# A change to a kernel

A Trainium2 kernel in Tile. Each change is traced through the code before it is run; then its result is given, and at the end why.

## The inputs

From the reference program:

~~~python
D_MODEL = 4096
BATCH = 1
SEQ = 256
DEPTH = 1
N_BRANCHES = 2
POOL_WIDTH = D_MODEL // 2
CONV_WIDTH = D_MODEL // 2
POOL_WINDOWS = (2, 4, 8, 16)
N_POOL_GROUPS = len(POOL_WINDOWS)
POOL_GROUP_DIM = POOL_WIDTH // N_POOL_GROUPS
CONV_K = 3
NORM_EPS = 1e-6
SPLIT_SIZES = (POOL_WIDTH, POOL_WIDTH, CONV_WIDTH, CONV_WIDTH, CONV_WIDTH, CONV_WIDTH,
               N_BRANCHES * D_MODEL)
PROJ_WIDTH = sum(SPLIT_SIZES)
SPLIT_POINTS = tuple(int(v) for v in np.cumsum(SPLIT_SIZES)[:-1])
kernel_name = "hybrid_pool_shortconv_gated_merge"
_drawn_inputs = setup_inputs
def setup_inputs(seed: int = 0) -> dict:
    key = jax.random.key(seed)
    ks = jax.random.split(key, 11)
    d = D_MODEL
    x = jax.random.normal(ks[0], (BATCH, SEQ, d), jnp.float32)
    norm_w = 1.0 + 0.02 * jax.random.normal(ks[1], (DEPTH, d), jnp.float32)
    w_in = jax.random.normal(ks[2], (DEPTH, d, PROJ_WIDTH), jnp.float32) * d ** -0.5
    pool_w = jax.random.normal(ks[3], (DEPTH, N_POOL_GROUPS, POOL_GROUP_DIM, POOL_GROUP_DIM), jnp.float32) * POOL_GROUP_DIM ** -0.5
    pool_scale = 1.0 + 0.1 * jax.random.normal(ks[4], (DEPTH, POOL_WIDTH), jnp.float32)
    conv_w = jax.random.normal(ks[5], (DEPTH, CONV_K, CONV_WIDTH), jnp.float32) * CONV_K ** -0.5
    conv_b = 0.02 * jax.random.normal(ks[6], (DEPTH, CONV_WIDTH), jnp.float32)
    gate_b = 0.02 * jax.random.normal(ks[7], (DEPTH, N_BRANCHES, d), jnp.float32)
    w_branch = jax.random.normal(ks[8], (DEPTH, N_BRANCHES, POOL_WIDTH, d), jnp.float32) * POOL_WIDTH ** -0.5
    w_out = jax.random.normal(ks[9], (DEPTH, d, d), jnp.float32) * d ** -0.5
    final_norm_w = 1.0 + 0.02 * jax.random.normal(ks[10], (d,), jnp.float32)
    return {"x": x, "norm_w": norm_w, "w_in": w_in, "pool_w": pool_w,
            "pool_scale": pool_scale, "conv_w": conv_w, "conv_b": conv_b,
            "gate_b": gate_b, "w_branch": w_branch, "w_out": w_out,
            "final_norm_w": final_norm_w}
def setup_inputs(seed=0):
    import zlib
    import numpy as np
    out = dict(_drawn_inputs(seed))
    spreads = {}
    factors = {'norm_w': 3.857, 'conv_b': 40.237, 'gate_b': 8.0, 'final_norm_w': 8.125, 'pool_scale': 8.0}
    for name, (base, spread) in spreads.items():
        noise = np.random.default_rng([zlib.crc32(name.encode()), seed]).standard_normal(out[name].shape)
        drawn = base * np.exp(spread * noise) if base else spread * noise
        out[name] = __import__('jax').numpy.asarray(drawn.astype(out[name].dtype))
    for name, factor in factors.items():
        out[name] = (out[name] * factor).astype(out[name].dtype)
    return out
~~~

## The kernel

This version passes the check below. Parts that the changes do not touch are left out, as marked.

~~~python
from collections import deque
from contextlib import ExitStack
import concourse.bass as bass
import concourse.tile as tile
from concourse import mybir
from concourse._compat import with_exitstack
from concourse.masks import make_identity
F32 = mybir.dt.float32
F32R = mybir.dt.float32r
BF16 = mybir.dt.bfloat16
AF = mybir.ActivationFunctionType
ALU = mybir.AluOpType
P = 128
T = 256
D = 4096
HALF = D // 2
NU = 1024
NH = 512
EPS = 1e-6
WINDOWS = (2, 4, 8, 16)
KB = 256
ND, NS, NB = 8, 6, 2
CELLS = 15
NRAW = 3
AHEAD = 4
TICK = 6
WARM = 18
TAIL = 3
SIX5 = "PPPPPSPSPSPSPSPS"
FIRST = (0, 1, 8, 2, 9, 3, 10, 11, 4, 12, 13, 5, 14, 6, 15, 7)
OPENED = 12
SIX4 = "PPPPSPSPSPSPSPSP"
SEVEN3 = "PPPSPSPSPSPSPSPS"
EIGHT3 = "PPPSSPSPSPSSPSPS"
EIGHT = "PSPSPSPSPSPSPSPS"
NINE = "PSPSPSPSSPSPSSPS"
HOST = "PPPBPPMMPSPSSPSSPSS"
OUT3 = "PSPSPSPSPSPSSPPP"
B0 = "PPPPSPSP"
B1 = "PSPSPSPP"
B1_LAST = "PSPPSPPP"
@with_exitstack
def hybrid_block(ctx: ExitStack, tc: tile.TileContext, x, xc, prm, rows_in, w_in, pool_w, w_branch, w_out, out):
    nc = tc.nc
    xf, of = x[0], out[0]
    gate_b, final_w = rows_in[0:2], rows_in[2]
    pin = tc.keep_in_program_order
    def act(dst, src, func=AF.Copy, **kw):
        return pin(nc.scalar.activation(dst, src, func, **kw))
    def tt(dst, a, b, op):
        return pin(nc.vector.tensor_tensor(out=dst, in0=a, in1=b, op=op))
    def mul(dst, a, b):
        return tt(dst, a, b, ALU.mult)
    def add(dst, a, b):
        return tt(dst, a, b, ALU.add)
    def sub(dst, a, b):
        return tt(dst, a, b, ALU.subtract)
    def stt(dst, a, s, b, op0, op1, **kw):
        return pin(nc.vector.scalar_tensor_tensor(out=dst, in0=a, scalar=s, in1=b, op0=op0, op1=op1, **kw))
    def load(dst, src):
        return pin(nc.sync.dma_start(dst, src))
    def feed(dst, src):
        return pin(nc.scalar.dma_start(dst, src))
    def move(dst, src):
        return pin(nc.gpsimd.dma_start(dst, src))
    def gather(dst, src):
        return pin(nc.gpsimd.dma_start(dst, src, accum_op=ALU.add))
    const = ctx.enter_context(tc.tile_pool(name="const", bufs=1))
    PSUM = bass.MemoryType.PSUM
    psum = ctx.enter_context(tc.tile_pool(name="psum", bufs=1, space=PSUM))
    dram = ctx.enter_context(tc.tile_pool(name="dram", bufs=1, space=bass.MemoryType.DRAM))
    def sb(name, shape, dt=F32):
        return const.tile(shape, dt, name=name)
    arena = sb("arena", [P, (4 * ND + 7 * NS + 8 * (NB - 1)) * KB], F32R)
    ring = sb("ring", [P, CELLS, 2, NH], F32R)
    raw = sb("raw", [P, NRAW, 2 * NU])
    E = sb("E", [P, 2, NU])
    Y = sb("Y", [P, 2, NU])
    sa = sb("sa", [P, 8, P])
    ident = sb("ident", [P, P])
    par = sb("par", [P, 112])
# ... lines 82 to 85 left out
    PE_ = [[psum.tile([P, NH], F32, name=f"sums{t}{n}") for n in range(2)] for t in range(2)]
    PF = [psum.tile([P, NH], F32, name=f"shared{i}") for i in range(4)]
    gates_d = dram.tile([2, 4, P, 2, NU], F32, name="gates_d")
    g_d = dram.tile([2, P, 2, NU], F32, name="g_d")
    y_d = dram.tile([2, 2, P, 4, 2, T], F32, name="y_d")
    m_d = dram.tile([4, P, 4, 2, T], F32, name="m_d")
    o_d = dram.tile([3, P, 2, NU], F32, name="o_d")
    xrows = xf.rearrange("(t p) d -> p t d", p=P)
    def norm_col(j):
        return par[:, j:j + 1]
    def tap_col(n, b):
        return par[:, 32 + 16 * n + b:33 + 16 * n + b]
    def bias_col(b):
        return par[:, 80 + b:81 + b]
    def scale_col(b):
        return par[:, 96 + b:97 + b]
    opening = ExitStack()
    ctx.enter_context(opening)
    op = opening.enter_context(tc.tile_pool(name="opening", bufs=1))
    extra = op.tile([P, NS, 2, P], F32R, name="extra")
    bands_open = ExitStack()
    ctx.enter_context(bands_open)
    band_pool = {}
    Q3, Q5, Q6, Q7, A12, A22, A11, A21 = range(8)
    LAST = ("s", NS + NB - 1)
    ninth = {}
    last_pair = {}
    def open_last(dt):
        stack = ExitStack()
        ctx.enter_context(stack)
        pool = stack.enter_context(tc.tile_pool(name="last", bufs=1, side="right"))
        last_pair.update(stack=stack, tile=pool.tile([P, 8 * KB], dt, name="last_pair"))
    open_last(F32R)
    def place(region):
        kind, i = region
        if kind == "p":
            return 4 * KB * i, 4
        if kind == "q":
            return (4 * ND + 14 + 4 * i) * KB, 4
        if i < NS:
            return (4 * ND + 7 * i) * KB, 7
        return (4 * ND + 7 * NS + 8 * (i - NS)) * KB, 8
    class Operand:
        def __init__(self, kind, region):
            self.o, room = place(region)
            n = 4 if kind == "P" else room
            self.kind, self.region, self.n = kind, region, n
            self.ready = False
        @property
        def view(self):
            n = self.n
            if self.region == LAST:
                q = last_pair["tile"][:, 0:n * KB]
            else:
                q = arena[:, self.o:self.o + n * KB]
            return q.rearrange("p (a o c) -> p a o c", a=2, o=n)
        def standing(self, k, t):
            i = (0 if self.kind == "P" else 4) + {(1, 0): 0, (1, 1): 1, (0, 0): 2, (0, 1): 3}[k, t]
            if i == self.n:
                e = extra[:, self.region[1]]
                return e[:, 0], e[:, 1]
            return self.view[:, 0, i], self.view[:, 1, i]
        def entry(self, i):
            if self.kind == "P":
                return (ninth["tile"][:, 0, i], ninth["tile"][:, 1, i]) if i < 4 else (
                    self.view[:, 0, i - 4], self.view[:, 1, i - 4])
            return self.view[:, 0, i], self.view[:, 1, i]
    class Ring:
        def __init__(self):
            self.head, self.live = 0, set()
        def alloc(self, n):
            cells = [(self.head + i) % CELLS for i in range(n)]
            if self.live & set(cells):
                return None
            self.live |= set(cells)
            self.head = (self.head + n) % CELLS
            return cells
        def release(self, cell):
            self.live.remove(cell)
    rg = Ring()
    def runs(cells):
        at = 0
        while at < len(cells):
            n = 1
            while at + n < len(cells) and cells[at + n] == cells[at] + n:
                n += 1
            yield slice(at, at + n), slice(cells[at], cells[at] + n)
            at += n
    def highs(cells, src):
        for i, c in runs(cells):
            act(ring[:, c, 0], src[:, i])
    def lows(cells, src):
        for i, c in runs(cells):
            sub(ring[:, c, 1], src[:, i], ring[:, c, 0].bitcast(F32))
    def high(cell, a=0, b=NH):
        return ring[:, cell, 0, a:b]
    def low(cell, a=0, b=NH):
        return ring[:, cell, 1, a:b]
    def quarters(tile_):
        return tile_.rearrange("p a (b c) -> p (a b) c", c=NH)
    class Step:
        def __init__(self, unit, kind, src=None, op=None, **kw):
            self.unit, self.kind, self.src, self.op = unit, kind, src, op
            self.__dict__.update(kw)
            self.raw = None
            self.prepared = False
            self.pre, self.mid = [], []
        def first(self):
            if self.kind == "B":
                return []
            def rounded(cells):
                self.q = self.raw.rearrange("p (i c) -> p i c", i=4)
                self.cells = cells
                if self in steps[:2]:
                    for i in range(4):
                        if self is steps[0] and i == 0:
                            copy(ring[:, cells[0], 0], self.q[:, 0])
                        else:
                            highs(cells[i:i + 1], self.q[:, i:i + 1])
                else:
                    highs(cells, self.q[:, 0:len(cells)])
            return [(3 if self.kind == "S" else 4, None, rounded)]
        def rest(self):
            if self.kind == "P":
                def rests(_):
                    if self in steps[:2]:
                        for i in range(4):
                            if self is steps[0] and i % 2 == 0:
                                x_low(0, 1 - i // 2)
                            lows(self.cells[i:i + 1], self.q[:, i:i + 1])
                    else:
                        lows(self.cells, self.q)
                return [(None, None, rests)] + self.mid
            if self.kind == "S":
                def added(_):
                    q = self.q
                    add(sums[:, 0:2], q[:, 3:4].to_broadcast([P, 2, NH]), q[:, 1:3])
                    add(sums[:, 2], sums[:, 0], q[:, 2])
                    add(sums[:, 3], sums[:, 2], q[:, 0])
                    lows(self.cells, q[:, 0:3])
                def split(cells):
                    self.sum_cells = cells
                    highs(cells[0:2], sums[:, 0:2])
                    highs(cells[2:4], sums[:, 2:4])
                    lows(cells, sums)
                return [(None, None, added)] + self.mid + [(4, None, split)]
            if self.kind == "B":
                def parts(cells):
                    self.cells = cells
                    highs(cells, quarters(E))
                    lows(cells, quarters(E))
                return [(4, lambda: self.unit.flags.get("base"), parts)]
            def pooled(cells):
                self.pool_cells = cells
                q = quarters(E)[:, 2 * self.g:2 * self.g + 2]
                highs(cells, q)
                lows(cells, q)
            return [(None, None, lambda _: lows(self.cells, self.q)),
                    (2, lambda: self.unit.flags.get(f"pooled{self.g}"), pooled)]
        def groups(self):
            gs = []
            if self is steps[0]:
                for k in (1, 0):
                    for n in (1, 0):
# ... lines 250 to 282 left out
    EB = [("E", t, n) for t in range(2) for n in range(2)]
    FB = [("F", t, n) for t in range(2) for n in range(2)]
    class Join:
        slot, prepared = None, False
    class Unit:
        def __init__(self, name, src, seq, ops, epi, scaled=False, before=None, dst=None):
            self.name, self.scaled, self.before, self.epi, self.dst = name, scaled, before, epi, dst or E
            self.flags = {}
            self.urgent, self.lead = None, 2
            self.pending = deque()
            self.join = Join()
            self.cornered = False
            self.steps = []
            for kind, i in seq:
                self.steps.append(Step(self, kind, src(i), ops[i], toks=(0, 1), halves=(0, 1), final=True,
                                       closing=False))
            self.rotates, self.late = True, False
            self.main = list(self.steps)
            self.main[-1].closing = self.main[-1].kind == "S"
            self.s = any(st.kind == "S" for st in self.steps)
            self.total, self.seen = {}, {}
            for st in self.main:
                if st.kind == "P":
                    for b in EB:
                        self.total[b] = self.total.get(b, 0) + 6
                else:
                    for b in FB + EB:
                        if b != ("E", 1, 0):
                            self.total[b] = self.total.get(b, 0) + 3
        def closed(self, banks):
            return all(self.seen.get(b, 0) == self.total.get(b, 0) for b in banks)
    def bank_of(b):
        kind, t, n = b
        return PF[2 * t + n] if kind == "F" else PE_[t][n]
    def shared(i):
        return PF[i]
    def evacuate(u, t, n):
        kw = dict(scale=rin[:, t:t + 1]) if u.scaled and not u.late else {}
        act(u.dst[:, t, n * NH:(n + 1) * NH], PE_[t][n], **kw)
    CORNER = {("F", 1, 1): 0, ("F", 0, 1): 1, ("F", 0, 0): 2, ("F", 1, 0): 3}
    def copy_corners(u):
        while u.pending and u.join.slot is not None:
            b = u.pending.popleft()
            act(u.join.slot[:, CORNER[b]], bank_of(b))
    def corner_sums(u):
        copy_corners(u)
        if u.cornered or u.pending or u.join.slot is None or not u.closed(FB):
            return
        u.cornered = True
        q = u.join.slot
        add(q[:, 0], q[:, 2], q[:, 0])
        add(q[:, 3], q[:, 0], q[:, 3])
        sub(q[:, 0:2], q[:, 1:2].to_broadcast([P, 2, NH]), q[:, 0::3])
    def combine(u):
        d = u.dst
        if u.s:
            corner_sums(u)
            assert u.cornered
            q = u.join.slot.rearrange("p (n t) c -> p t n c", n=2)
            d4 = d.rearrange("p t (n c) -> p t n c", n=2)
            if u.late:
                for t in range(2):
                    gather(d4[:, t], q[:, t])
            elif u.scaled:
                for t in range(2):
                    stt(d4[:, t], q[:, t], rin[:, t:t + 1], d4[:, t], ALU.mult, ALU.add)
            else:
                add(d4, d4, q)
            u.join.prepared = True
        u.flags["base"] = True
        quiet[0] = now[0] + QUIET
        if u.urgent:
            u.urgent()
    def corners(d):
        def q(t, n):
            return d[:, t, n * NH:(n + 1) * NH]
        act(q(0, 1), shared(0))
        add(q(1, 0), q(0, 1), shared(3))
        add(q(1, 1), q(1, 0), shared(2))
        sub(d[:, :, 0:NH], shared(1).rearrange("p (o n) -> p o n", o=1).to_broadcast([P, 2, NH]),
            d[:, 1].rearrange("p (n c) -> p n c", n=2))
    def transposes(src, done):
        items = []
        for j in range(4):
            def f(j=j):
                for i in range(2):
                    for t in range(2):
                        c = (2 * j + i) * P
                        pin(nc.tensor.transpose(shared(j)[:, i * T + t * P:i * T + (t + 1) * P],
                                                src[:, t, c:c + P], ident))
                done(j)
            items.append(f)
        return items
    def pairs(items):
        return [lambda a=a, b=b: (a(), b()) for a, b in zip(items[::2], items[1::2])]
    def put(dst, src):
        for k in range(2):
            move(dst[:, :, 1 - k], src.rearrange("p (q k) t -> p q k t", k=2)[:, :, k])
    def chan(tile_):
        return tile_.rearrange("p a n -> p (a n)").rearrange("p (b t) -> p b t", t=T)
    def bankview(j):
        return shared(j).rearrange("p (b t) -> p b t", t=T)
    def gap(n):
        return [None] * n
    units = []
    x_regions = [("p", i) for i in range(ND)] + [("s", i) for i in range(NS + NB)]
    def make_ops(kinds):
        return [Operand(k, r) for k, r in kinds]
    x_ops = make_ops([("P" if r[0] == "p" else "S", r) for r in x_regions])
    y_ops = [make_ops([("P", ("p", i)) for i in range(6)] + [("S", ("s", i)) for i in (0, 1)]),
             make_ops([("P", r) for r in (("p", 6), ("p", 7), ("q", 0), ("q", 1), ("q", 2))] +
                      [("S", ("s", i)) for i in (6, 4, 5)])]
    m_ops = make_ops([("P" if r[0] == "p" else "S", r) for r in x_regions])
    def sequence(text, np_, total, both):
        text = [c for c in text if c in "PS"]
        ns = text.count("S")
        assert len(text) == total
        ss = list(range(np_, np_ + ns))
        ps = list(range(np_)) + list(range(np_ + ns, total))
        assert total - np_ - ns <= both
        return [(c, (ss if c == "S" else ps).pop(0)) for c in text]
    def seq_x(text):
        if text is FIRST:
            return [("P", i) for i in FIRST]
        if text is NINE:
            ps, ss = list(range(ND - 1)), list(range(ND, ND + NS + NB)) + [ND - 1]
            return [(c, (ss if c == "S" else ps).pop(0)) for c in text]
        return sequence(text, ND, ND + NS + NB, NB)
    def seq_y(text):
        return sequence(text, 8 - text.count("S"), 8, 0)
    def in_unit(name, col, epi, text, **kw):
        units.append(Unit(name, lambda i: w_in[col // NU, i], seq_x(text), x_ops, epi, scaled=True, **kw))
        units[-1].text = text
        return units[-1]
    def silu_y(late):
        def silu(t):
            act(Y[:, t], Y[:, t], AF.Silu, **(dict(scale=rin[:, t:t + 1]) if late else {}))
        return gap(18 if late else 3) + [lambda: silu(0), None, lambda: silu(1)]
    def rescale(d):
        return gap(18) + [lambda: act(d[:, 0], d[:, 0], scale=rin[:, 0:1]), None,
                          lambda: act(d[:, 1], d[:, 1], scale=rin[:, 1:2])]
    def conv_units(c, first):
        base = 2 * HALF + c * NU
        def b_epi(u):
            def copy(j):
                act(chan(Y)[:, 2 * j:2 * j + 2], bankview(j))
            return gap(6) + transposes(E, copy) + [lambda: move(g_d[c], Y)]
        def c_epi(u):
            def copy(j):
                if j == 3:
                    for i in range(4):
                        act(chan(E)[:, 2 * i:2 * i + 2], bankview(i))
            def taps(j):
                v, y = chan(E)[:, 2 * j:2 * j + 2], chan(Y)
                for i in range(2):
                    b = 2 * j + i
                    kb = 8 * c + b
                    act(y[:, b], v[:, i], AF.Identity, scale=tap_col(2, kb), bias=bias_col(kb))
                for i in range(2):
                    b = 2 * j + i
                    kb = 8 * c + b
                    for s in (1, 2):
                        stt(y[:, b, s:], v[:, i, 0:T - s], tap_col(2 - s, kb), y[:, b, s:], ALU.mult, ALU.add)
            items = gap(6) + pairs(transposes(E, copy)) + gap(1)
            for j, n in enumerate((1, 7, 9, 9)):
                items += gap(n) + [lambda j=j: taps(j)]
            return items + [lambda: move(E, g_d[c])] + gap(6) + [lambda: mul(E, E, Y), lambda: put(y_d[1, c], chan(E))]
        in_unit(f"cz{c}", base + 3 * HALF, lambda u: silu_y(False), FIRST if first else SIX4, dst=Y)
        in_unit(f"cb{c}", base + HALF, b_epi, EIGHT).urgent = lambda: mul(E, E, Y)
        u = in_unit(f"cu{c}", base, lambda u: rescale(Y) + (band_items(0) if c == 0 else []), EIGHT3, dst=Y)
        u.late, u.rotates = True, False
        in_unit(f"cc{c}", base + 2 * HALF, c_epi, EIGHT).urgent = lambda: mul(E, E, Y)
    def pool_units(c):
        u = in_unit(f"pz{c}", HALF + c * NU, lambda u: silu_y(c == 1) + (gap(4) + band_items(1) if c else []),
                    HOST if c else SIX4, dst=Y)
        if c:
            u.late, u.rotates = True, False
        in_unit(f"pu{c}", c * NU, lambda u: [], EIGHT).urgent = lambda: None
    def band_items(c):
        if c == 0:
            pool = bands_open.enter_context(tc.tile_pool(name="bands", bufs=1))
            band_pool.update(cnt=pool.tile([P, 2], F32, name="cnt"),
                             bands=pool.tile([P, 2, T], F32R, name="bands"),
                             edge=pool.tile([P, 2, P], F32R, name="edge"),
                             ic=pool.tile([P, 16], F32, name="ic"))
            for t in range(16):
                pin(nc.gpsimd.memset(band_pool["ic"][:, t:t + 1], 1.0 / (t + 1)))
        cnt, bands, edge = (band_pool[k] for k in ("cnt", "bands", "edge"))
        def scratch(g):
            return sa[:, 4 + 2 * g:6 + 2 * g].rearrange("p o c -> p (o c)")
        def select(q, pattern, base, mult):
            pin(nc.gpsimd.affine_select(out=q, in_=q, pattern=pattern, base=base, channel_multiplier=mult,
                                        compare_op=ALU.is_ge, fill=0.0))
        def trailing():
            for g in range(2):
                w, q = WINDOWS[2 * c + g], scratch(g)[:, 0:P]
                pin(nc.gpsimd.memset(q, 1.0))
                select(q, [[-1, P]], 0, 1)
                select(q, [[1, P]], w - 1, -1)
        def counts():
            for g in range(2):
                pin(nc.vector.tensor_reduce(out=cnt[:, g:g + 1], in_=scratch(g)[:, 0:P], axis=mybir.AxisListType.X,
                                            op=ALU.add))
            pin(nc.vector.tensor_scalar(out=cnt, in0=cnt, scalar1=-1.0, scalar2=None, op0=ALU.mult))
        def leading():
            for g in range(2):
                w, q = WINDOWS[2 * c + g], scratch(g)
                pin(nc.gpsimd.memset(q, 1.0))
                select(q, [[1, T]], 0, -1)
                select(q, [[-1, T]], w - 1, 1)
        def finished():
            for g in range(2):
                w, q = WINDOWS[2 * c + g], scratch(g)
                stt(edge[:, g], ident, -float(w), q[:, 0:P], ALU.mult, ALU.add)
                stt(bands[:, g, 0:P], ident, cnt[:, g:g + 1], q[:, 0:P], ALU.mult, ALU.add)
                pin(nc.vector.tensor_copy(bands[:, g, P:T], q[:, P:T]))
        return [trailing] + gap(4) + [counts, leading] + gap(4) + [finished]
    def band_sums(st):
        c = st.band
        for b in range(8):
# ... lines 503 to 506 left out
            bands, edge = band_pool["bands"], band_pool["edge"]
            pin(nc.tensor.matmul(o, high(c0, *ab), bands[:, g], start=True, stop=False))
            pin(nc.tensor.matmul(o, low(c0, *ab), bands[:, g], start=False, stop=False))
            pin(nc.tensor.matmul(o[:, P:T], high(c1, *ab), edge[:, g], start=False, stop=False))
            pin(nc.tensor.matmul(o[:, P:T], low(c1, *ab), edge[:, g], start=False, stop=True))
        for q in st.cells:
            rg.release(q)
        e = chan(E)
        for i in range(2):
            w = WINDOWS[2 * c + i]
            for j in (2 * i, 2 * i + 1):
                act(e[:, 2 * j:2 * j + 2], bankview(j), scale=1.0 / w)
                mul(e[:, 2 * j:2 * j + 2, 0:w - 1], bankview(j)[:, :, 0:w - 1],
                    band_pool["ic"][:, None, 0:w - 1].to_broadcast([P, 2, w - 1]))
            st.unit.flags[f"pooled{i}"] = True
    def mix(st):
        g = st.g
        for t in range(2):
            o = shared(2 * g + t)
            for k in range(4):
                ab = (k % 2) * T + t * P, (k % 2) * T + (t + 1) * P
                ah, al = high(st.pool_cells[k // 2], *ab), low(st.pool_cells[k // 2], *ab)
                h, l = high(st.cells[k]), low(st.cells[k])
                for i, (a, b) in enumerate(((ah, h), (ah, l), (al, h))):
                    pin(nc.tensor.matmul(o, a, b, start=(k, i) == (0, 0), stop=(k, i) == (3, 2)))
        for q in st.cells + st.pool_cells:
            rg.release(q)
        cs = slice(g * NH, (g + 1) * NH)
        for t in range(2):
            mul(Y[:, t, cs], shared(2 * g + t), Y[:, t, cs])
        if g == 1:
            c = st.c
            def copy(j):
                for i in range(2):
                    b = 2 * j + i
                    act(chan(E)[:, b], bankview(j)[:, i], scale=scale_col(8 * c + b))
            queue.extend(gap(3) + transposes(Y, copy) + [lambda: put(y_d[0, c], chan(E))])
    def gate_unit(n, c):
        def epi(u):
            def bias(t):
                gather(E[:, t], gate_b[n, None, c * NU:(c + 1) * NU].to_broadcast([P, NU]))
            def ninth_in():
                move(sa[:, 4:].rearrange("p o c -> p (o c)"), xc[ND - 1])
            def ninth_scaled():
                for k in range(2):
                    v = sa[:, 6 - 2 * k:8 - 2 * k]
                    act(v, v, scale=norm_col(2 * (ND - 1) + k))
            def ninth_high():
                act(ninth["tile"][:, 0], sa[:, 0:4])
            def ninth_low():
                sub(ninth["tile"][:, 1], sa[:, 0:4], ninth["tile"][:, 0].bitcast(F32))
            pause = gap(12)
            if (n, c) == (0, 0):
                ninth_in()
                pause = [ninth_scaled, None, lambda: sums_s(sa)] + gap(3) + [ninth_high, None, ninth_low] + gap(3)
            return (rescale(E) if u.late else gap(1)) + [lambda: bias(0), lambda: bias(1)] + pause + [
                lambda: act(E[:, 0], E[:, 0], AF.Sigmoid), None,
                lambda: act(E[:, 1], E[:, 1], AF.Sigmoid), lambda: move(gates_d[n, c], E)] + (
                    [lambda: move(Y, gates_d[0, 0])] if (n, c) == (1, 3) else [])
        text = HOST if (n, c) == (0, 0) else SEVEN3 if (n, c) == (1, 3) else NINE
        u = in_unit(f"g{n}_{c}", 6 * HALF + n * D + c * NU, epi, text)
        u.rotates, u.late = False, (n, c) != (1, 3)
    def spare():
        return last_pair["tile"].rearrange("p (a n) -> p a n", a=2)
    def branch_unit(n, c):
        def epi(u):
            if n == 0:
                return gap(8) + [lambda: mul(Y, E, Y)]
            turned = spare() if c < 3 else Y
            def gated():
                mul(E, E, spare())
                if c == 3:
                    last_pair["stack"].close()
                    open_last(F32R)
                    last_pair["again"] = True
            def copy(j):
                act(chan(turned)[:, 2 * j:2 * j + 2], bankview(j))
            def stored():
                put(m_d[c], chan(turned))
                merged[c] = now[0] + STORED
            return [lambda: move(spare(), gates_d[1, c])] + gap(6) + [gated, lambda: add(E, E, Y), None,
                lambda: c < 3 and move(Y, gates_d[0, c + 1])] + gap(3) + pairs(transposes(E, copy)) + [stored]
        text = (B1_LAST if c == 3 else B1) if n else B0
        u = Unit(f"b{n}_{c}", lambda i: w_branch[n, c, i], seq_y(text), y_ops[n], epi)
        u.urgent, u.lead, u.rotates = (lambda: None), 3, False
        units.append(u)
    merged = {}
    def out_unit(c):
        cs = slice(c * NU, (c + 1) * NU)
        def start():
            move(Y[:, 0], final_w[None, cs].to_broadcast([P, NU]))
        def epi(u):
            def row(t):
                gather(E[:, t], xrows[:, t, cs])
            def square(t):
                act(Y[:, 1], E[:, t], AF.Square, accum_out=ossq[:, t, c:c + 1])
            return gap(1) + [lambda: row(0), lambda: row(1)] + gap(14) + [
                lambda: square(0), lambda: square(1),
                lambda: mul(E, E, Y[:, 0:1].to_broadcast([P, 2, NU])), lambda: move(o_d[c], E)]
        text = (SIX5, EIGHT, EIGHT, OUT3)[c]
        units.append(Unit(f"o{c}", lambda i: w_out[c, i], seq_x(text), m_ops, epi, before=start))
    def sums_s(st):
        sub(st[:, Q5], st[:, A21], st[:, A22])
        sub(st[:, Q6], st[:, Q5], st[:, A11])
        sub(st[:, Q7], st[:, A11], st[:, A21])
        add(st[:, Q3], st[:, A12], st[:, Q6])
    def copy(dst, src):
        return pin(nc.vector.tensor_copy(dst, src))
    def x_fill(o, st):
        sums_s(st)
        copy(o.view[:, 0], st[:, 0:o.n])
        sub(o.view[:, 1], st[:, 0:o.n], o.view[:, 0].bitcast(F32))
        o.ready = True
    class Fill:
        def __init__(self, o, src, free, ready):
            self.o, self.free, self.ready, self.src = o, free, ready, src
            self.at = self.st = None
            self.phase = self.due = 0
        def fetch(self, st):
            self.at, self.st = now[0], st
            move(st[:, 4:8].rearrange("p o c -> p (o c)"), self.src)
        def advance(self, force):
            o, q = self.o, self.st[:, 0:self.o.n] if self.o.kind == "S" else self.st[:, 4:8]
            if not force and (now[0] < self.due or (self.phase != 1 and now[0] < quiet[0])):
                return False
            if self.phase == 0 and o.kind == "S":
                sums_s(self.st)
                self.phase, self.due = 1, now[0] + 4
            elif self.phase < 2:
                act(o.view[:, 0], q)
                self.phase, self.due = 2, now[0] + 1
            else:
                sub(o.view[:, 1], q, o.view[:, 0].bitcast(F32))
                o.ready = True
                fills.remove(self)
            return True
    stages = [sa]
    fills = deque()
    now, quiet = [0], [0]
    LANDING, STORED, QUIET = 8, 7, 5
    def pop_fill(force=None):
        now[0] += 1
        for f in list(fills):
            if f.at is not None and f.free() and (now[0] >= f.at + LANDING or f.o is force):
                if f.advance(f.o is force):
                    break
        used = [f.st for f in fills if f.at is not None]
        nxt = next((f for f in fills if f.at is None), None)
        if nxt is None or not nxt.ready():
            return
        st = next((q for q in stages if not any(q is u for u in used)), None)
        if st is not None:
            nxt.fetch(st)
    conv_units(0, True)
    conv_units(1, False)
    for c in range(2):
        pool_units(c)
    for c_ in range(4):
        for n_ in range(2):
            gate_unit(n_, c_)
    last_x = units[-1]
# ... lines 668 to 672 left out
    def insert(u, c, owner):
        ms = [Step(owner, "M", pool_w[2 * c + g], g=g, c=c) for g in range(2)]
        main = list(u.main)
        u.steps = [Step(owner, "B", band=c) if k == "B" else ms.pop(0) if k == "M" else main.pop(0)
                   for k in u.text]
    names = {u.name: u for u in units}
    insert(names["pz1"], 0, names["pu0"])
# ... lines 680 to 684 left out
    for o in x_ops + y_ops[0] + y_ops[1] + m_ops:
        o.left = sum(1 for s in steps if s.op is o)
    def freed(o):
        if o.region == LAST:
            return lambda: "again" in last_pair
        return lambda: all(p.left == 0 for p in o.prev)
    warm = op.tile([P, 2 * P], BF16, name="warm")
# ... lines 692 to 694 left out
    for _ in range(WARM):
        pin(nc.tensor.matmul(shared(3)[:, 0:2 * P], warm[:, 0:P], warm, start=True, stop=True))
    def rstd_of(q, r, name):
        a = q.shape[1]
        m = sb(f"{name}_m", [P, a])
        s = sb(f"{name}_s", [P, a])
        pin(nc.vector.tensor_reduce(out=m, in_=q, axis=mybir.AxisListType.X, op=ALU.add))
        pin(nc.vector.tensor_scalar(out=m, in0=m, scalar1=1.0 / D, scalar2=EPS, op0=ALU.mult, op1=ALU.add))
        act(s, m, AF.Sqrt)
        pin(nc.vector.reciprocal(out=r, in_=s))
        mul(m, m, r)
        stt(m, m, -0.5, r, ALU.mult, ALU.mult)
        stt(r, m, 1.5, r, ALU.add, ALU.mult)
    def fetch_rows(c):
        (move if c else load)(E, xrows[:, :, c * NU:(c + 1) * NU])
    def square(c):
        q = E
        act(q[:, 0], q[:, 0], AF.Square, accum_out=ssq[:, 0, c:c + 1])
        stt(q[:, 1], q[:, 1], 1.0, q[:, 1], ALU.mult, ALU.mult, accum_out=ssq[:, 1, c:c + 1])
    first_order = FIRST
    xt = Y.rearrange("p a n -> p (a n)").rearrange("p (s o c) -> p s o c", s=4, c=P)
    def fetch_x(j):
        q, src = xt[:, j % 4].rearrange("p o c -> p (o c)"), xc[first_order[j]]
        if j:
            load(q, src)
        else:
            load(q[:, 0:2 * P], src[:, 0:2 * P])
            feed(q[:, 2 * P:], src[:, 2 * P:])
    staged = [j for j in range(16) if x_ops[first_order[j]].kind == "S"]
    def x_low(j, k):
        i, s = first_order[j], slice(2 - 2 * k, 4 - 2 * k)
        o = x_ops[i]
        stt(o.view[:, 1, s], xt[:, j % 4, s], norm_col(2 * i + k), o.view[:, 0, s].bitcast(F32),
            ALU.mult, ALU.subtract)
    def x_direct(j):
        i = first_order[j]
        o, q = x_ops[i], xt[:, j % 4]
        for k in (1, 0):
            s = slice(2 - 2 * k, 4 - 2 * k)
            act(o.view[:, 0, s], q[:, s], scale=norm_col(2 * i + k))
        if j:
            for k in (1, 0):
                x_low(j, k)
        o.ready = True
    def x_scale(j):
        i = first_order[j]
        q = xt[:, j % 4]
        for k in range(2):
            act(sa[:, 6 - 2 * k:8 - 2 * k], q[:, 2 - 2 * k:4 - 2 * k], scale=norm_col(2 * i + k))
    def x_sums(j):
        o = x_ops[first_order[j]]
        x_fill(o, sa)
        if o.n == 7:
            e = extra[:, o.region[1]]
            copy(e[:, 0], sa[:, A21])
            sub(e[:, 1], sa[:, A21], e[:, 0].bitcast(F32))
    def item(fn, *args):
        return (None, None, lambda _: fn(*args))
    def before(i, fn, *args):
        steps[i].pre.append(item(fn, *args))
# ... lines 755 to 762 left out
    def root():
        rstd_of(ssq, rin[:, 0:2], "rin")
        pin(nc.vector.tensor_scalar(out=rin[:, 2:3], in0=rin[:, 1:2], scalar1=-1.0, scalar2=None, op0=ALU.mult))
# ... lines 766 to 779 left out
    def lay(i, items):
        work.extend((i, size, guard, fn) for size, guard, fn in items)
    def done(i):
        steps[i].prepared = True
# ... lines 784 to 800 left out
    def pump():
        while True:
            moved = False
            nl = state["nl"]
            if nl < len(loaded) and (nl < NRAW or loaded[nl - NRAW].prepared):
                issue_load(loaded[nl])
                state["nl"] += 1
                moved = True
            if work and work[0][0] <= state["limit"]:
                i, size, guard, fn = work[0]
                ready = steps[i].src is None or steps[i].raw is not None
                if ready and (guard is None or guard()):
                    block = rg.alloc(size) if size else True
                    if block is not None:
                        work.popleft()
                        fn(block)
                        moved = True
            if not moved:
                return
    def flush():
        while queue:
            f = queue.popleft()
            if f:
                f()
    def tick():
        if queue:
            f = queue.popleft()
            if f:
                f()
        pop_fill()
    def multiply(u, st, group):
        b, mm, release = group
        ps = bank_of(b)
        for lhs, rhs in mm:
            n = u.seen.get(b, 0)
            pin(nc.tensor.matmul(ps, lhs, rhs, start=n == 0, stop=n == u.total[b] - 1))
            u.seen[b] = n + 1
        for part in release:
            rg.release(part)
        state["mm"] += len(mm)
    def after_group(u, b, st):
        if u is not last:
            if b in u.total and u.closed([b]) and b not in u.flags:
                u.flags[b] = True
                if b[0] == "E":
                    evacuate(u, b[1], b[2])
                else:
                    u.pending.append(b)
        if u.s and u is not last:
            corner_sums(u)
        while state["mm"] >= TICK:
            state["mm"] -= TICK
            tick()
        state["limit"] = state["now"] + min(AHEAD, state["now"] + 1)
        if u.urgent and st is u.steps[-1]:
            state["limit"] = state["now"] + u.lead
        pump()
    fetch_x(0)
    act(ssq[:, 0, 0:1], ident[:, 0:1])
    pump()
    def room(o):
        return range(o.o, o.o + (4 if o.region[0] in "pq" else 7 if o.region[1] < NS else 8) * KB, KB)
    holders = {c: o for o in x_ops for c in room(o)}
    for ops in (y_ops[0], y_ops[1], m_ops):
        for o in ops:
            o.prev = [holders[c] for c in room(o) if c in holders]
        for o in ops:
            holders.update((c, o) for c in room(o))
    def queue_fills():
        for n in range(2):
            for i in [s.op for s in names[f"b{n}_0"].main]:
                j = y_ops[n].index(i)
                fills.append(Fill(i, y_d[n, j // 4][:, j % 4].rearrange("p k t -> p (k t)"), freed(i),
                                  lambda: True))
        for o in [s.op for s in names["o0"].main]:
            j = m_ops.index(o)
            c = j // 4
            fills.append(Fill(o, m_d[c][:, j % 4].rearrange("p k t -> p (k t)"), freed(o),
                              lambda c=c: c in merged and now[0] >= merged[c]))
    def run_step(u, st):
        if st.kind in "BM":
            (band_sums if st.kind == "B" else mix)(st)
            state["mm"] += 10 if st.kind == "B" else 24
            after_group(u, None, st)
            return
        while not st.op.ready:
            pop_fill(st.op)
        gs = st.groups()
        for i, g in enumerate(gs):
            multiply(u, st, g)
            if i == len(gs) - 1:
                st.op.left -= 1
            after_group(u, g[0], st)
    for u in units:
        if u.name == "b0_0":
            last_pair["stack"].close()
            open_last(F32)
        if not u.rotates:
            u.join.slot = quarters(Y if u.name[0] == "g" else spare() if u.name[0] == "b" else E)
        if u is names["g1_0"]:
            bands_open.close()
            ninth["stack"] = ExitStack()
            ctx.enter_context(ninth["stack"])
            pool = ninth["stack"].enter_context(tc.tile_pool(name="ninth", bufs=1))
            ninth["tile"] = pool.tile([P, 2, 4, P], F32R, name="ninth")
        if u is last_x:
            ninth["stack"].close()
            more = ctx.enter_context(tc.tile_pool(name="more", bufs=1))
            stages.append(more.tile([P, 8, P], F32, name="sb"))
            queue_fills()
        if u is last:
            break
        for st in u.steps:
            assert st.prepared, (u.name, st.kind)
            run_step(u, st)
            state["now"] += 1
            if state["now"] == OPENED:
                opening.close()
                sums = ctx.enter_context(tc.tile_pool(name="parts", bufs=1)).tile([P, 4, NH], F32, name="parts")
            pump()
            if u.before and st is u.steps[len(u.steps) * 3 // 4]:
                flush()
                u.before()
        flush()
        combine(u)
        queue.extend(u.epi(u))
        pump()
    parked = {}
    def unpark(c):
        i = len(loaded) + c
        parked[c] = raw[:, i % NRAW].rearrange("p (t n) -> p t n", t=2)
        load(parked[c], o_d[c])
    lead = last.steps[:-TAIL]
    combined = False
    for st in lead:
        assert st.prepared, (last.name, st.kind)
        run_step(last, st)
        state["now"] += 1
        pump()
        if st is lead[len(lead) // 2]:
            flush()
            last.before()
        if not combined and last.closed(FB):
            combined = True
            flush()
            rest = sums.rearrange("p (t a) n -> p t (a n)", t=2)
            move(rest, xrows[:, :, 3 * NU:])
            corners(E)
            root_ = sb("root", [P, 1])
            queue.extend([None] * 4 + [lambda: add(E, E, rest), lambda: act(root_, rin[:, 0:1], AF.Sqrt)])
    flush()
    for c in range(3):
        unpark(c)
    def finish_half(t, n):
        cs = slice(n * NH, (n + 1) * NH)
        add(E[:, t, cs], PE_[t][n], E[:, t, cs])
        act(sa[:, 4 * n:4 * n + 4].rearrange("p o c -> p (o c)"), E[:, t, cs], AF.Square,
            accum_out=ossq[:, t, 3 + n:4 + n])
        mul(rest[:, t, cs], E[:, t, cs], Y[:, 0, cs])
    def finish(t):
        r = rout[:, t:t + 1]
        rstd_of(ossq[:, t:t + 1], r, f"rout{t}")
        for c in range(4):
            v = rest[:, t] if c == 3 else parked[c][:, t]
            if c == 1:
                act(v, v, scale=r)
            else:
                pin(nc.vector.tensor_scalar(out=v, in0=v, scalar1=r, scalar2=None, op0=ALU.mult))
# ... lines 969 to 983 left out
def kernel(**inputs):
# ... lines 985 to 989 left out
    def pairs_of(w):
        k, n = w.shape
        return w.reshape(k // 256, 2, 128, n // 1024, 2, 512)[:, ::-1, :, :, ::-1].transpose(3, 0, 2, 1, 4, 5).reshape(
            n // 1024, k // 256, 128, 2048)
    def channels(a):
        return a.reshape(-1, 128).T
# ... lines 996 to 1009 left out
    for name, a in data.items():
        a = _np.ascontiguousarray(a)
        arrays[f"in_{name}_dram"] = a
        args.append(nc.dram_tensor(f"in_{name}_dram", a.shape, _mybir.dt.from_np(a.dtype), kind="ExternalInput").ap())
    args.append(nc.dram_tensor("out_0_dram", (1, 256, 4096), _mybir.dt.float32, kind="ExternalOutput").ap())
# ... lines 1015 to 1019 left out
~~~

## The check

Each version is built for the chip and then run in the instruction-level simulator with its race detector on. The run must end, and the outputs must be finite and agree with the reference within bounds. A version can fail by a data race, a semaphore race, a deadlock, NaN or inf, wrong values, a read of memory that it has not written, or a refusal by the build. The simulator fills memory that was never written with NaN and refuses most reads of bytes that still belong to an earlier tile. Tile gives a tile its slot at its first write; tiles of one tag take their slots in the order in which the code first writes them, while other ready work may be reordered; a deadlock over slots is found when the kernel is built.

## Change 1, to the kernel above

~~~diff
--- before.py
+++ after.py
@@ -31,9 +31,11 @@
 OPENED = 12
 SIX4 = "PPPPSPSPSPSPSPSP"
 SEVEN3 = "PPPSPSPSPSPSPSPS"
-EIGHT3 = "PPPSSPSPSPSSPSPS"
+EIGHT3 = "PPPSPSPSSPSPSSPS"
 EIGHT = "PSPSPSPSPSPSPSPS"
 NINE = "PSPSPSPSSPSPSSPS"
+NINE_A = "PSPSSPSPSSPSPSPS"
+NINE_B = "PSPSPSPSSPSSPSPS"
 HOST = "PPPBPPMMPSPSSPSSPSS"
 OUT3 = "PSPSPSPSPSPSSPPP"
 B0 = "PPPPSPSP"
@@ -108,7 +110,7 @@
     band_pool = {}
     Q3, Q5, Q6, Q7, A12, A22, A11, A21 = range(8)
     LAST = ("s", NS + NB - 1)
-    ninth = {}
+    side = {}
     last_pair = {}
     def open_last(dt):
         stack = ExitStack()
@@ -147,8 +149,8 @@
             return self.view[:, 0, i], self.view[:, 1, i]
         def entry(self, i):
             if self.kind == "P":
-                return (ninth["tile"][:, 0, i], ninth["tile"][:, 1, i]) if i < 4 else (
-                    self.view[:, 0, i - 4], self.view[:, 1, i - 4])
+                s = side["tile"]
+                return (s[:, 0, i], s[:, 1, i]) if i < 4 else (self.view[:, 0, i - 4], self.view[:, 1, i - 4])
             return self.view[:, 0, i], self.view[:, 1, i]
     class Ring:
         def __init__(self):
@@ -220,14 +222,17 @@
                 def added(_):
                     q = self.q
                     add(sums[:, 0:2], q[:, 3:4].to_broadcast([P, 2, NH]), q[:, 1:3])
+                    lows(self.cells[2:3], q[:, 2:3])
                     add(sums[:, 2], sums[:, 0], q[:, 2])
+                    lows(self.cells[0:2], q[:, 0:2])
                     add(sums[:, 3], sums[:, 2], q[:, 0])
-                    lows(self.cells, q[:, 0:3])
                 def split(cells):
                     self.sum_cells = cells
                     highs(cells[0:2], sums[:, 0:2])
-                    highs(cells[2:4], sums[:, 2:4])
-                    lows(cells, sums)
+                    for i in (2, 3):
+                        highs(cells[i:i + 1], sums[:, i:i + 1])
+                    lows(cells[0:2], sums[:, 0:2])
+                    lows(cells[2:4], sums[:, 2:4])
                 return [(None, None, added)] + self.mid + [(4, None, split)]
             if self.kind == "B":
                 def parts(cells):
@@ -350,6 +355,7 @@
                 add(d4, d4, q)
             u.join.prepared = True
         u.flags["base"] = True
+        hush[0] = now[0] + (HUSH if u.late else 0)
         quiet[0] = now[0] + QUIET
         if u.urgent:
             u.urgent()
@@ -404,7 +410,7 @@
     def seq_x(text):
         if text is FIRST:
             return [("P", i) for i in FIRST]
-        if text is NINE:
+        if text.count("S") > NS + NB:
             ps, ss = list(range(ND - 1)), list(range(ND, ND + NS + NB)) + [ND - 1]
             return [(c, (ss if c == "S" else ps).pop(0)) for c in text]
         return sequence(text, ND, ND + NS + NB, NB)
@@ -414,6 +420,16 @@
         units.append(Unit(name, lambda i: w_in[col // NU, i], seq_x(text), x_ops, epi, scaled=True, **kw))
         units[-1].text = text
         return units[-1]
+    def side_items():
+        i = ND - 1
+        def scaled():
+            for k in range(2):
+                v = sa[:, 6 - 2 * k:8 - 2 * k]
+                act(v, v, scale=norm_col(2 * i + k))
+        move(sa[:, 4:].rearrange("p o c -> p (o c)"), xc[i])
+        return [scaled, None, lambda: sums_s(sa)] + gap(3) + [
+            lambda: act(side["tile"][:, 0], sa[:, 0:4]), None,
+            lambda: sub(side["tile"][:, 1], sa[:, 0:4], side["tile"][:, 0].bitcast(F32))]
     def silu_y(late):
         def silu(t):
             act(Y[:, t], Y[:, t], AF.Silu, **(dict(scale=rin[:, t:t + 1]) if late else {}))
@@ -438,28 +454,29 @@
                     b = 2 * j + i
                     kb = 8 * c + b
                     act(y[:, b], v[:, i], AF.Identity, scale=tap_col(2, kb), bias=bias_col(kb))
-                for i in range(2):
-                    b = 2 * j + i
-                    kb = 8 * c + b
-                    for s in (1, 2):
+                for s in (1, 2):
+                    for i in range(2):
+                        b = 2 * j + i
+                        kb = 8 * c + b
                         stt(y[:, b, s:], v[:, i, 0:T - s], tap_col(2 - s, kb), y[:, b, s:], ALU.mult, ALU.add)
             items = gap(6) + pairs(transposes(E, copy)) + gap(1)
-            for j, n in enumerate((1, 7, 9, 9)):
+            for j, n in enumerate((1, 7, 8, 8)):
                 items += gap(n) + [lambda j=j: taps(j)]
             return items + [lambda: move(E, g_d[c])] + gap(6) + [lambda: mul(E, E, Y), lambda: put(y_d[1, c], chan(E))]
-        in_unit(f"cz{c}", base + 3 * HALF, lambda u: silu_y(False), FIRST if first else SIX4, dst=Y)
-        in_unit(f"cb{c}", base + HALF, b_epi, EIGHT).urgent = lambda: mul(E, E, Y)
-        u = in_unit(f"cu{c}", base, lambda u: rescale(Y) + (band_items(0) if c == 0 else []), EIGHT3, dst=Y)
+        u = in_unit(f"cz{c}", base + 3 * HALF, lambda u: silu_y(u.late) + (gap(4) + side_items() if first else []),
+                    FIRST if first else SIX4, dst=Y)
+        u.rotates, u.late = first, not first
+        in_unit(f"cb{c}", base + HALF, b_epi, NINE_B if c else NINE_A).urgent = lambda: mul(E, E, Y)
+        u = in_unit(f"cu{c}", base, lambda u: rescale(Y), EIGHT3, dst=Y)
         u.late, u.rotates = True, False
-        in_unit(f"cc{c}", base + 2 * HALF, c_epi, EIGHT).urgent = lambda: mul(E, E, Y)
+        in_unit(f"cc{c}", base + 2 * HALF, c_epi, NINE_A).urgent = lambda: mul(E, E, Y)
     def pool_units(c):
-        u = in_unit(f"pz{c}", HALF + c * NU, lambda u: silu_y(c == 1) + (gap(4) + band_items(1) if c else []),
-                    HOST if c else SIX4, dst=Y)
-        if c:
-            u.late, u.rotates = True, False
+        u = in_unit(f"pz{c}", HALF + c * NU, lambda u: silu_y(True) + gap(4) + band_items(c), HOST if c else SIX4, dst=Y)
+        u.late, u.rotates = True, False
         in_unit(f"pu{c}", c * NU, lambda u: [], EIGHT).urgent = lambda: None
     def band_items(c):
         if c == 0:
+            side["stack"].close()
             pool = bands_open.enter_context(tc.tile_pool(name="bands", bufs=1))
             band_pool.update(cnt=pool.tile([P, 2], F32, name="cnt"),
                              bands=pool.tile([P, 2, T], F32R, name="bands"),
@@ -545,20 +562,7 @@
         def epi(u):
             def bias(t):
                 gather(E[:, t], gate_b[n, None, c * NU:(c + 1) * NU].to_broadcast([P, NU]))
-            def ninth_in():
-                move(sa[:, 4:].rearrange("p o c -> p (o c)"), xc[ND - 1])
-            def ninth_scaled():
-                for k in range(2):
-                    v = sa[:, 6 - 2 * k:8 - 2 * k]
-                    act(v, v, scale=norm_col(2 * (ND - 1) + k))
-            def ninth_high():
-                act(ninth["tile"][:, 0], sa[:, 0:4])
-            def ninth_low():
-                sub(ninth["tile"][:, 1], sa[:, 0:4], ninth["tile"][:, 0].bitcast(F32))
-            pause = gap(12)
-            if (n, c) == (0, 0):
-                ninth_in()
-                pause = [ninth_scaled, None, lambda: sums_s(sa)] + gap(3) + [ninth_high, None, ninth_low] + gap(3)
+            pause = side_items() + gap(3) if (n, c) == (0, 0) else gap(12)
             return (rescale(E) if u.late else gap(1)) + [lambda: bias(0), lambda: bias(1)] + pause + [
                 lambda: act(E[:, 0], E[:, 0], AF.Sigmoid), None,
                 lambda: act(E[:, 1], E[:, 1], AF.Sigmoid), lambda: move(gates_d[n, c], E)] + (
@@ -642,8 +646,8 @@
             return True
     stages = [sa]
     fills = deque()
-    now, quiet = [0], [0]
-    LANDING, STORED, QUIET = 8, 7, 5
+    now, quiet, hush = [0], [0], [0]
+    LANDING, STORED, QUIET, HUSH = 8, 7, 5, 14
     def pop_fill(force=None):
         now[0] += 1
         for f in list(fills):
@@ -652,7 +656,7 @@
                     break
         used = [f.st for f in fills if f.at is not None]
         nxt = next((f for f in fills if f.at is None), None)
-        if nxt is None or not nxt.ready():
+        if nxt is None or not nxt.ready() or now[0] < hush[0]:
             return
         st = next((q for q in stages if not any(q is u for u in used)), None)
         if st is not None:
@@ -891,6 +895,11 @@
             if i == len(gs) - 1:
                 st.op.left -= 1
             after_group(u, g[0], st)
+    def open_side():
+        stack = ExitStack()
+        ctx.enter_context(stack)
+        pool = stack.enter_context(tc.tile_pool(name="side", bufs=1))
+        side.update(stack=stack, tile=pool.tile([P, 2, 4, P], F32R, name="side"))
     for u in units:
         if u.name == "b0_0":
             last_pair["stack"].close()
@@ -899,12 +908,9 @@
             u.join.slot = quarters(Y if u.name[0] == "g" else spare() if u.name[0] == "b" else E)
         if u is names["g1_0"]:
             bands_open.close()
-            ninth["stack"] = ExitStack()
-            ctx.enter_context(ninth["stack"])
-            pool = ninth["stack"].enter_context(tc.tile_pool(name="ninth", bufs=1))
-            ninth["tile"] = pool.tile([P, 2, 4, P], F32R, name="ninth")
+            open_side()
         if u is last_x:
-            ninth["stack"].close()
+            side["stack"].close()
             more = ctx.enter_context(tc.tile_pool(name="more", bufs=1))
             stages.append(more.tile([P, 8, P], F32, name="sb"))
             queue_fills()
@@ -917,6 +923,7 @@
             if state["now"] == OPENED:
                 opening.close()
                 sums = ctx.enter_context(tc.tile_pool(name="parts", bufs=1)).tile([P, 4, NH], F32, name="parts")
+                open_side()
             pump()
             if u.before and st is u.steps[len(u.steps) * 3 // 4]:
                 flush()
~~~

### Trace

1. Hunks in order.
 - Texts: `EIGHT3` reordered; `NINE_A`, `NINE_B` added.
 - `ninth` becomes `side`, also in `entry`.
 - `added` reorders its `lows` into the ring cells; `split` keeps its order and cuts the `highs`/`lows` into smaller calls.
 - `combine` sets `hush[0]`; `pop_fill` reads it.
 - `seq_x` tests the S count instead of `is NINE`.
 - `side_items` is lifted out of the gate epilogue and also queued after cz0.
 - `taps` swaps its loops; gaps 9, 9 become 8, 8.
 - cz1 and pz0 become late and non-rotating; cb and cc use nine-S texts; `band_items(0)` moves from cu0 to pz0 and closes `side`.
 - `open_side` is called at `OPENED` and at g1_0; the pool closes at `band_items(0)` and at `last_x`.

2. Texts counted. `NINE_A` = PSPSSPSPSSPSPSPS has S at 2,4,5,7,9,10,12,14,16: nine, and seven P. `NINE_B` has S at 2,4,6,8,9,11,12,14,16: nine. New `EIGHT3` has S at 4,6,8,9,11,13,14,16: eight, so `sequence` gets 8 P and 8 S, and its assert holds. `HOST` has seven S, `EIGHT` eight, so `text.count("S") > NS + NB` (8) picks only the nine-S texts. Their lists are ps 0..6 and ss 8..15 then 7, both used up exactly.

3. Is `side["tile"]` written before its first read? It is read by an S step on operand 7 (kind "P", `entry(i<4)`), the last S, hence step 16 of cb0. The pool opens when `state["now"] == OPENED` (12), inside cz0. At the end of cz0 the epilogue issues `move(sa[:, 4:]..., xc[i])` and queues gap 3, silu, None, silu, gap 4, then scaled, None, sums, gap 3, high, None, low: 19 ticks. cb0 runs 7 P × 24 + 9 S × 21 = 357 multiplies, about 59 ticks, and its last step starts near tick 56. Both halves are therefore written long before the read.

4. Is `sa` free at that DMA? The operands staged through `sa` (`x_scale`, `x_sums`) belong to `FIRST`, whose last staged entry is operand 15 at position 14, used as a step of cz0. The move is traced after that, and Tile tracks the reads and writes of `sa`. The next users are `scratch(g)` in `band_items(0)`, now after pz0, and the g0_0 side items, after the bands of c=1 have run in pu1. Separate in trace order.

5. Lifetime of the first `side` pool. Readers are cb0, cc0, cb1 and cc1. `band_items(0)` is called when pz0's epilogue list is built, after all of these, and pz0, pu0, pz1, pu1, g0_0 have at most eight S. The second opening stands at the head of g1_0; the queued items of g0_0 look up `side["tile"]` lazily, on ticks inside g1_0. The NINE gate units after it read the second tile. `last_x` (g1_3, SEVEN3) closes it and reads none.

6. Pool order on the left side: opening, closed; parts; side, closed; bands, closed at g1_0; side, closed; more. Each close takes the top pool. Space: parts 4×512×4 = 8 KiB plus side 2×4×128×4 = 4 KiB is 12 KiB. The earlier version held parts plus ninth, the same 12 KiB, with the 8 KiB right-hand `last` tile. No new peak.

7. cz1 late: `join.slot = quarters(E)`, dst Y, while cc0's queued epilogue still uses E and Y. Does a corner copy into E come before that epilogue is done with E? The epilogue has 6 + 2 + 1 + (2+8+9+9) + 1 + 6 + 2 = 46 ticks, ending in `mul(E, E, Y)` and the `put`. `SIX4` has its last S at index 14; indices 0 to 13 are 9 P + 5 S = 321 multiplies, tick 53. F banks close only in that last S step, E banks no earlier. 46 is below 53, so trace order is right; Tile then holds the ScalarE write to E until the DMA read of it has completed. pz0 after cc1 has the same text and the same numbers.

8. Arithmetic of the late path. `evacuate` drops the scale when `u.late`, `combine` does `gather(d4[:, t], q[:, t])`, then silu uses `scale=rin[:, t:t + 1]`. An ACTIVATE computes func(scale·in + bias) by the Trainium skill's ScalarE page, so the value is silu(rin·(E part + corners)), as before. Accumulating DMAs lose writes that land between their read and write (the DMA page); here the accumulating DMA goes out from GpSimd, the evacuation precedes it and silu follows it by Tile's dependencies, and the two gathers touch disjoint t halves. Legal on that queue.

9. PSUM: transposes of an epilogue write `shared(j)` while the next unit multiplies. b_epi transposes fall on ticks 7 to 10; cu starts PPP, 12 ticks before any F bank. c_epi's fall on 7 and 8; `SIX4` starts PPPP, 16 ticks. cb and cc now start PS, as `EIGHT` did, and follow cz and cu, whose epilogues (silu, side items, rescale) touch no PSUM. Clear.

10. Bands: pz0's epilogue is 21 + 4 + 12 = 37 ticks inside pu0's 60, and pu0 is flushed before its combine. The first B step is in pz1. So `bands`, `edge` and `ic` exist and are written first. The c=1 bands are queued after pz1, whose B step has passed.

11. `added`: `lows(self.cells[2:3], q[:, 2:3])` and `[0:2]` cover the same three cells; `sums[:, 2]` and `[:, 3]` keep their order. `split` covers highs 0–1, 2, 3 and lows 0–1, 2–3: all four, and `runs` handles a wrap at 15. The `taps` swap keeps s=1 before s=2 for each b.

12. Ring: could `assert st.prepared` trip? SS needs 7 + 7 = 14 of 15 cells; SPSSPSSPS of `NINE_B` already occurs in `HOST`, and SPSSPS in `NINE`. The joins of cz1 and pz0 no longer rotate. `issue_load` and the building of `loaded` are left out, so the exact rotation of `raw` cannot be traced.

13. `hush`: could a forced fill spin for ever? `pop_fill` adds one to `now[0]` at each call, so the 14 expire; fills are queued only from `last_x`, after g0_3, the last late unit. The fill order is unchanged. It ends.

14. Weighing: no fault is found. The riskiest new access is the corner copy of cz1 and pz0 into E under cc's epilogue; the counts 46 against 53, with the flush before `combine`, close it. What remains open is the unseen load rotation. The forecast is a pass.

Verdict before the run: it passes the check (chance of passing: 87 in 100).

### Result

The version passed the check. It also gave the right result on a Trainium2 chip.

## Why change 1 passed

A near version deadlocked:

~~~text
DeadlockException: Deadlock detected!
  line 1021, in kernel: with _tile.TileContext(nc) as tc:
~~~

From that version to this one:

~~~diff
--- before.py
+++ after.py
@@ -422,5 +422,5 @@
         return units[-1]
     def side_items():
-        i, q = ND - 1, side["tile"]
+        i = ND - 1
         def scaled():
             for k in range(2):
@@ -429,5 +429,6 @@
         move(sa[:, 4:].rearrange("p o c -> p (o c)"), xc[i])
         return [scaled, None, lambda: sums_s(sa)] + gap(3) + [
-            lambda: act(q[:, 0], sa[:, 0:4]), None, lambda: sub(q[:, 1], sa[:, 0:4], q[:, 0].bitcast(F32))]
+            lambda: act(side["tile"][:, 0], sa[:, 0:4]), None,
+            lambda: sub(side["tile"][:, 1], sa[:, 0:4], side["tile"][:, 0].bitcast(F32))]
     def silu_y(late):
         def silu(t):
~~~

The place most easily broken is `side_items`. It is used twice: after cz0 and in g0_0's epilogue. `queue.extend(u.epi(u))` runs at the end of g0_0. At that moment `side["tile"]` is still the first tile, whose pool `band_items(0)` closed with `side["stack"].close()`. `open_side()` puts the second tile in place only at the head of g1_0, and the queued items run on g1_0's ticks.

The near version had `i, q = ND - 1, side["tile"]`, which binds at the call. Its g0_0 items therefore wrote the first tile after that pool had closed and later pools had been opened, and the second tile had no writer. The build answered `Deadlock detected!`. The message names no pair. Likely the pools opened after the close wait for the first tile's release, while that release waits for accesses traced after them.

Here `lambda: act(side["tile"][:, 0], sa[:, 0:4])` looks the tile up when it runs, after `open_side()`. After cz0 both forms give the same tile, since `open_side()` ran at `OPENED`.

The deciding rule comes from the code: a lookup such as `side["tile"]` is made when the queued function runs if it stands inside that function, and at the call if it stands outside. That the early lookup ends in a deadlock comes from the message and from the diff, which changes nothing else; whether the write after the pool's close or the second tile without a writer set it off, the message does not say.

The trace in hindsight. Step 5 decided it: "the queued items of g0_0 look up `side["tile"]` lazily, on ticks inside g1_0" is exactly the line that the near version lacked. The trace did not say what an early lookup would do, and step 14 ranked the corner copy into E as the riskiest access instead. The recount agrees: 357 multiplies in cb0, 19 ticks of cz0's epilogue, 46 against 53 ticks, 37 against 60, and 8 + 4 = 12 KiB. Step 12 left the rotation of `raw` open, because `issue_load` and the building of `loaded` are not printed; the pass settles that no assert tripped. The run on the chip also gave the right result.

To carry over. When a helper that queues lambdas is shared between two lifetimes of a tile held in a dict, check whether the tile is looked up at the call or when the lambda runs, and which pool is open at each moment.
